# A change to a kernel

A Trainium2 kernel in raw Bass. Each change is traced through the code before it is run; then its result is given, and at the end why.

## The inputs

From the reference program:

~~~python
D_MODEL = 1024
BATCH = 1
SEQ = 256
DEPTH = 2
HEAD_DIM = 64
ROT_DIM = HEAD_DIM // 4
ROPE_THETA = 500000.0
NORM_EPS = 1e-6
MIX_WIDTH = D_MODEL
S5_WIDTH = MIX_WIDTH // 2
S5_GROUP = 16
S5_GROUPS = S5_WIDTH // S5_GROUP
S5_STATE = 64
MOBA_WIDTH = MIX_WIDTH - S5_WIDTH
MOBA_HEADS = MOBA_WIDTH // HEAD_DIM
MOBA_BLOCK = 256
MOBA_TOPK = 3
MOBA_QCHUNK = 32
EVEN_SPLITS = (S5_WIDTH, MOBA_WIDTH, MOBA_WIDTH, MOBA_WIDTH)
EVEN_PROJ = sum(EVEN_SPLITS)
RWKV_WIDTH = MIX_WIDTH // 2
RWKV_HEADS = RWKV_WIDTH // HEAD_DIM
RWKV_W_LORA = 64
RWKV_A_LORA = 64
RWKV_G_LORA = 128
RWKV_GN_EPS = 64e-5
RWKV_SPLITS = (RWKV_WIDTH, RWKV_WIDTH, RWKV_WIDTH, RWKV_W_LORA, RWKV_A_LORA, RWKV_G_LORA)
RWKV_PROJ = sum(RWKV_SPLITS)
DSA_WIDTH = MIX_WIDTH - RWKV_WIDTH
DSA_HEADS = DSA_WIDTH // HEAD_DIM
DSA_IDX_HEADS = 4
DSA_IDX_DIM = HEAD_DIM
DSA_TOPK = 256
DSA_QBLOCK = 128
DSA_SPLITS = (DSA_WIDTH, HEAD_DIM, HEAD_DIM, DSA_IDX_HEADS * DSA_IDX_DIM, DSA_IDX_DIM, DSA_IDX_HEADS)
~~~

The reference program's inputs, by name, type and shape:

~~~text
x: float32 [1, 256, 1024]
e_norm_mix: float32 [1, 1024]
e_w_in: float32 [1, 1024, 2048]
s5_a_re: float32 [1, 32, 64]
s5_a_im: float32 [1, 32, 64]
s5_log_dt: float32 [1, 32]
s5_b_re: float32 [1, 32, 64, 16]
s5_b_im: float32 [1, 32, 64, 16]
s5_c_re: float32 [1, 32, 16, 64]
s5_c_im: float32 [1, 32, 16, 64]
s5_d: float32 [1, 512]
s5_glu_w: float32 [1, 512, 512]
s5_glu_b: float32 [1, 512]
e_w_out: float32 [1, 1024, 1024]
e_norm_ffn: float32 [1, 1024]
ffn_w_gate: float32 [1, 1024, 2816]
ffn_w_up: float32 [1, 1024, 2816]
ffn_w_down: float32 [1, 2816, 1024]
o_norm_mix: float32 [1, 1024]
o_w_in: float32 [1, 1024, 2756]
rwkv_mu: float32 [1, 1792]
rwkv_w0: float32 [1, 512]
rwkv_w_up: float32 [1, 64, 512]
rwkv_a0: float32 [1, 512]
rwkv_a_up: float32 [1, 64, 512]
rwkv_g_up: float32 [1, 128, 512]
rwkv_k_k: float32 [1, 512]
rwkv_k_a: float32 [1, 512]
rwkv_r_k: float32 [1, 8, 64]
rwkv_ln_w: float32 [1, 512]
rwkv_ln_b: float32 [1, 512]
o_w_out: float32 [1, 1024, 1024]
o_norm_ffn: float32 [1, 1024]
moe_router: float32 [1, 1024, 8]
moe_w_gate: float32 [1, 8, 1024, 3584]
moe_w_up: float32 [1, 8, 1024, 3584]
moe_w_down: float32 [1, 8, 3584, 1024]
final_norm: float32 [1024]
~~~

## The kernel

This version passes the check below. Parts that the changes do not touch are left out, as marked.

~~~python
import math
from contextlib import ExitStack
import numpy as np
import concourse.bass as bass
from concourse import mybir
D, T, P = 1024, 256, 128
KD, NT = D // P, T // P
HD, HEADS = 64, 8
MW = HEADS * HD
KM = MW // P
G5, C5, N5 = 32, 16, 64
FFN, FFE, NE = 2816, 3584, 8
FB = 512
RWKV_COLS = 3 * MW + 64 + 64 + 128
# ... lines 15 to 21 stand in the diff
WARM = {"norm_in": [0, 5, 5, 5], "norm_out": [8, 12, 14, 10], "tilde": 3, "group_norm": 8,
        "routing": 3}
PAIR_SLOTS = 3
ARENA = 14120
# ... lines 26 to 91 left out
def const_layout():
    off, n = {}, 0
    for name, a in constants().items():
        off[name] = (n, a.shape[1])
# ... lines 96 to 109 left out
def trunk(nc, a, consts_dram, out):
    f32, i32 = mybir.dt.float32, mybir.dt.int32
    ALU, ACT, AX = mybir.AluOpType, mybir.ActivationFunctionType, mybir.AxisListType.X
    ADD, SUB, MUL = ALU.add, ALU.subtract, ALU.mult
    v, act_, pe_ = nc.vector, nc.scalar, nc.tensor
    ctx = ExitStack()
    def sb(name, cols, dt=f32, rows=P):
        return ctx.enter_context(nc.sbuf_tensor(name, [rows, cols], dt))
    sems = {}
    def sem(name):
        if name not in sems:
            sems[name] = ctx.enter_context(nc.semaphore(name))
        return sems[name]
# ... lines 123 to 132 left out
    with ExitStack() as views:
        ring_r, ring2_r, arena_r, yT_r = (views.enter_context(nc.sbuf_tensor(n + "_r", [P, w], f32r)) for n, w in spans)
    ring, ring2, arena, yT_flat = (sb(n, w) for n, w in spans)
    coff, ncon = const_layout()
    NFIRST = coff["perm"][0]
    con = sb("con", ncon)
    hT = sb("hT", KD * T)[:, :].rearrange("p (k t) -> p k t", k=KD)
    xnT = sb("xnT", KD * T)[:, :].rearrange("p (k t) -> p k t", k=KD)
    yT = yT_flat[:, :].rearrange("p (k t) -> p k t", k=KD)
    pcol = sb("pcol", NVEC)
    bank = [ctx.enter_context(nc.psum_tensor(f"bank{i}", [P, 512], f32)) for i in range(8)]
# ... lines 144 to 154 left out
    def slot(s, w=KD * FB):
        buf, at = (ring, s) if s < PAIR_SLOTS else (ring2, s - PAIR_SLOTS)
        return buf[:, at * KD * FB:at * KD * FB + w]
    L0, end = carve(arena, 0, [("uT", KM * T), ("qT", KM * T), ("kT", KM * T), ("V", NT * MW),
# ... lines 159 to 162 left out
    pre, end = carve(ring2, free_slots, [("xtok", NT * D), ("vecs", P), ("Bx", 512), ("Bs", 512),
# ... lines 164 to 166 left out
    s5w, end = carve(ring2, free_slots, [("rn", 2 * T), ("sn", 4 * T), ("cs", 4 * T), ("ta", 2 * T),
                                        ("tb", 2 * T), ("scan", 4 * T), ("oc", 4 * T), ("os", 4 * T)])
    assert end <= (SLOTS - PAIR_SLOTS) * KD * FB
    att, _ = carve(xnT.rearrange("p k t -> p (k t)"), 0, [("rope", 1024), ("p", 1024)])
# ... lines 171 to 195 left out
    NFFN = 7
    NRAW = [n for n in range(NB0) if nblocks[n][0] == "o_w_in"][-1]
    NH0 = 2 * (NRAW - NFFN)
    slot_sem = [sem(f"slot{i}_loaded") for i in range(SLOTS)]
    slot_of = [n if n < NFFN else 3 + (n - NFFN) % 4 for n in range(NB0)]
    loads_of = [slot_of[:n + 1].count(slot_of[n]) for n in range(NB0)]
    used_when = [(sem("u_done"), 2)] + [(sem("proj_done"), 2 * n) for n in (1, 2, 3)]
    used_when += [(sem("z_done"), 2), (sem("into_h"), 2), (sem("into_h"), 4)]
    used_when += [(sem("lo_done"), 2 * (n - NFFN) + 2) for n in range(NFFN, NRAW)]
    used_when += [(sem("odd_proj"), 6), (sem("into_h"), 10), (sem("into_h"), 12)]
# ... lines 206 to 208 left out
    def odd_ready(i):
        if i == 10 or i % 2 == 0:
            return sem("odd_proj"), i // 2 + 1
        return sem("pair_used"), H_ODD + i + 1
    def pair(h, w=2048):
        o = (h % 3) * KD * FB
        return ring_r[:, o:o + w], ring_r[:, o + 2048:o + 2048 + w]
# ... lines 216 to 233 left out
    def flat(ap):
        return ap.rearrange("p a b -> p (a b)")
    L1, end = carve(arena, 0, [("shift", 14 * T), ("draw", 8 * T), ("kd", T), ("kid", T), ("Vd", NT * HD),
# ... lines 237 to 241 left out
    sc, end = carve(ring, 0, [("lw", KM * T), ("L", KM * T), ("Em", KM * T), ("KK", KM * T), ("A", KM * T),
# ... lines 243 to 245 left out
    sc6, end = carve(ring2, (6 - PAIR_SLOTS) * KD * FB, [("Z", MW), ("U", MW), ("S", MW // 2), ("Slam", MW // 2), ("ya", MW),
# ... lines 247 to 265 left out
    WT = sc["WT"].rearrange("p (i f n) -> p i f n", i=2, f=KM)
    Sc, Slam = (sc[n].rearrange("p (f n) -> p f n", f=KM) for n in ("S", "Slam"))
# ... lines 268 to 274 stand in the diff
                               ("cnt", 4 * NE), ("oh", ITEMS * NE), ("ohx", ITEMS * NE),
                               ("off", ITEMS * NE), ("offi", ITEMS), ("slotp", NT * (ITEMS + 1)), ("gatep", NT * ITEMS), ("ef", ITEMS + 1)])
    assert end <= ARENA, end
    work_list = sb("work_list", ITEMS + 1, i32)
    mtok = MO["xtok"].rearrange("p (t d) -> p t d", t=NT)
# ... lines 280 to 291 stand in the diff
    slotp, gatep = (MO[n].rearrange("p (t i) -> p t i", t=NT) for n in ("slotp", "gatep"))
    NFC = FFE // FB
    expert_blocks = []
    for c_ in range(NFC):
        expert_blocks += [("moe_w_gate", c_), ("moe_w_up", c_)]
        if c_:
# ... lines 298 to 320 stand in the diff
    plan = []
    for b in range(NB5 + 1):
        plan.append(("s5", b))
        lo, hi = b * len(fillers) // NB5, min((b + 1) * len(fillers) // NB5, len(fillers))
        plan += fillers[lo:hi]
    ffn_steps = [({"ffn_w_gate": "gate", "ffn_w_up": "up", "ffn_w_down": "down"}[n_], c_ // FB)
# ... lines 327 to 334 left out
    def _(sp):
        s5_in = sem("s5_loaded")
        def s5_eigenvalues():
            for i, name in enumerate(["s5_a_re", "s5_a_im"]):
                for half in range(2):
                    sp.dma_start(small[i][:, N5 * half:N5 * half + N5], a[name][0]).then_inc(sem("s5_a_loaded"), 16)
            sp.dma_start(small[2][:, 0:1], a["s5_log_dt"][0].rearrange("(g o) -> g o", o=1)).then_inc(
# ... lines 342 to 353 left out
        sp.dma_start(xtok, a["x"][0].rearrange("(t p) d -> p t d", p=P)).then_inc(sem("x_loaded"), 16)
        sp.dma_start(con[:, 0:NFIRST], consts_dram[:, 0:NFIRST]).then_inc(sem("consts_loaded"), 16)
        s5_eigenvalues()
        s5_inputs()
        for n, (name, c, w) in enumerate(nblocks):
            if n == 0:
                sp.wait_ge(sem("vecs_loaded"), 16 * len(VECS))
            if n == 1:
                s5_outputs()
                sp.dma_start(con[:, NFIRST:], consts_dram[:, NFIRST:]).then_inc(sem("all_consts_loaded"), 16)
            if n in (5, 6):
                sp.wait_ge(sem("s5_out"), NB5)
                sp.wait_ge(sem("y_used"), NB5)
# ... lines 367 to 406 stand in the diff
        n_items = sp.value_load(work_list[0:1, ITEMS:ITEMS + 1], min_val=NE, max_val=ITEMS)
        with sp.If(n_items > NE):
            with sp.Fori(NE, n_items) as it:
                load_expert(it, sp.value_load(work_list[0:1, bass.ds(it, 1)], min_val=0, max_val=NE - 1))
        sp.wait_ge(sem("y_final"), NT)
        sp.dma_start(out[0].rearrange("(t p) d -> p t d", p=P), htok).then_inc(sem("out_stored"), 16)
        sp.wait_ge(sem("out_stored"), 16)
    @block.gpsimd
    def _(pool):
# ... lines 416 to 420 left out
        def link(ins):
            chain[0] += 1
            ins.then_inc(sem("pool_chain"), 1)
            pool.wait_ge(sem("pool_chain"), chain[0])
# ... lines 425 to 449 left out
        for t in range(NT):
            for dst, src in ((Kh, shf[:, 4:8, :]), (Bh, Ag)):
                for ci in range(2):
                    c = 2 * t + ci
                    cs_ = slice(CHUNK * c, CHUNK * c + CHUNK)
                    pl.tensor_tensor(dst[:, :, cs_], src[:, :, cs_],
                                     lam[:, :, c:c + 1].to_broadcast([P, KM, CHUNK]), MUL).then_inc(
# ... lines 457 to 459 left out
            pl.tensor_tensor(mk, mk, pair_mask[:, None, :].to_broadcast([P, HEADS, P]), MUL).then_inc(
# ... lines 461 to 470 left out
    def _(act):
# ... lines 472 to 480 left out
        def link(ins):
            chain[0] += 1
            ins.then_inc(sem("act_chain"), 1)
            act.wait_ge(sem("act_chain"), chain[0])
        def norm(n, h_ready):
# ... lines 486 to 490 left out
            act_.activation(rstd[:, :], ss_bank(n), ACT.Sqrt, scale=1.0 / D, bias=C("eps")).then_inc(
                sem("rms_done"), 1)
        def h0(i):
            if i >= 2:
                act.wait_ge(sem("x_T"), 1 + i)
                act_.activation(flat(hT[:, 2 * i:2 * i + 2, :]), bank[1 + i][:, :], ACT.Copy).then_inc(
# ... lines 497 to 502 left out
        for i in range(2):
            act.wait_ge(sem("u_done"), i + 1)
            act_.activation(flat(uT[:, 2 * i:2 * i + 2, :]), bank[i][:, :], ACT.Copy).then_inc(
# ... lines 506 to 538 left out
        for what, i in plan:
            if what == "s5" and i + 1 < NB5:
                tables(i + 1)
            elif what == "proj":
                act.wait_ge(sem("proj_done"), i + 1)
                dst = [flat(qT[:, 0:2]), flat(qT[:, 2:4]), flat(kT[:, 0:2]), flat(kT[:, 2:4]),
# ... lines 545 to 556 left out
        def split_hi(n, x):
# ... lines 558 to 560 left out
                act.wait_ge(sem("pair_used"), h - 2)
            src = raw_half(n, x)
            act_.activation(pair(h, src.shape[1])[0], src, ACT.Copy).then_inc(sem("hi_done"), 1)
# ... lines 564 to 573 left out
        for h in range(3, 2 * len(ffn_steps) + 3):
            kind, c = ffn_steps[(h - 4) // 2] if h >= 4 and h % 2 == 0 else ("", 0)
            if kind == "gate":
                w = min(FB, FFN - c * FB) // P
                act.wait_ge(sem("pair_used"), h - 2)
# ... lines 579 to 583 left out
            kind, c = ffn_steps[(h - 5) // 2] if h >= 5 and h % 2 == 1 else ("", 0)
# ... lines 585 to 588 left out
                    act.wait_ge(sem("pair_used"), 2 * ffn_steps.index(("down", c - 2)) + 2)
# ... lines 590 to 593 left out
        for dst, name in ((L1["WA"][0:64, :], "rwkv_w_up"), (L1["WA"][64:128, :], "rwkv_a_up"),
                          (L1["GU"], "rwkv_g_up")):
            act.dma_start(dst, a[name][0]).then_inc(sem("lora_loaded"), 16)
        for dst, name in ((L1["lnw"], "rwkv_ln_w"), (L1["lnb"], "rwkv_ln_b")):
            act.dma_start(dst, a[name][0:1, :].to_broadcast([P, MW])).then_inc(sem("lora_loaded"), 16)
# ... lines 599 to 647 left out
        def rwkv_step(u):
# ... lines 649 to 659 left out
            elif u == 4:
                act.wait_ge(*step("kk_inv"))
                act_.activation(sc["tmp"].rearrange("p (i d) -> p i d", d=HD),
                                L1["st8"][:, 0:16][:, :, None].to_broadcast([P, 16, HD]), ACT.Copy).then_inc(
# ... lines 664 to 667 left out
        def yc_copy(t):
            act.wait_ge(sem("yc_T"), t + 1)
            act_.activation(yT[:, 0:KM, t * P:t * P + P], bank[6][:, :].rearrange("p (k n) -> p k n", k=KM),
                            ACT.Copy).then_inc(sem("yc_copied"), 1)
        for t in range(NT):
# ... lines 673 to 679 left out
            for i, n in enumerate(("Vt", "Kt", "Bt", "At")):
                act.wait_ge(sem("tok_T"), 4 * t + i + 1)
                act_.activation(sc[n], bank[6 + i % 2][:, :], ACT.Copy).then_inc(sem("tok_copied"), 1)
# ... lines 683 to 685 left out
            act_.activation(sc["GV"], bank[0][:, :], ACT.Copy).then_inc(sem("GV_copied"), 1)
            act.wait_ge(sem("WT_done"), t + 1)
            act_.activation(WT[:, 1], bank[7][:, 0:T].rearrange("p (f n) -> p f n", f=KM), ACT.Copy).then_inc(
# ... lines 689 to 691 left out
            act_.activation(L1["bon"], bank[7][:, T:T + HEADS], ACT.Copy).then_inc(sem("gate_copied"), 1)
            for ci in range(2):
                c, R = 2 * t + ci, slice(CHUNK * ci, CHUNK * ci + CHUNK)
                act.wait_ge(*((sem("U_done"), c) if c else (sem("U0_done"), 1)))
                act_.activation(sc["U"][R, 0:T], Ubank[0][R, :], ACT.Copy).then_inc(sem("U_copied"), 1)
            act.wait_ge(sem("ya_done"), t + 1)
            act_.activation(sc["yb"], sc["ya"], ACT.Square).then_inc(sem("ya_squared"), 1)
            act.wait_ge(sem("gn_var"), t + 1)
# ... lines 700 to 718 stand in the diff
            for i in range(2):
                act.wait_ge(sem("xtok_T"), 2 * t + i + 1)
                act_.activation(mtok[:, t, 512 * i:512 * i + 512], bank[i][:, :], ACT.Copy).then_inc(
                    sem("xtok_copied"), 1)
        for t in range(NT):
            for i in range(2):
# ... lines 725 to 769 stand in the diff
                                   accum_out=MO["m12"][:, 8 + t:9 + t])
        link(last)
        act_.activation(MO["m12"][:, 10:12], MO["m12"][:, 8:10], ACT.Sqrt, scale=1.0 / D, bias=C("eps")).then_inc(
            sem("final_rms"), 1)
    @block.vector
    def _(dve):
        chain = [0]
        def link(ins):
            chain[0] += 1
            ins.then_inc(sem("dve_chain"), 1)
            dve.wait_ge(sem("dve_chain"), chain[0])
        for i in range(2):
            dve.wait_ge(sem("x_T"), i + 1)
            v.tensor_copy(flat(hT[:, 2 * i:2 * i + 2, :]), bank[1 + i][:, :]).then_inc(sem("x_copied"), 1)
# ... lines 784 to 816 left out
        v.tensor_tensor(fr_, t14, t15, SUB).then_inc(step("s5_angle")[0], 1)
# ... lines 818 to 849 left out
        v.tensor_tensor(pre["M2"], pre["M2"], pre["Bs"], SUB).then_inc(step("bbar_done")[0], 1)
# ... lines 851 to 866 left out
        def scans(b):
            A, B = bank[2 * (b % 2)], bank[2 * (b % 2) + 1]
# ... lines 869 to 941 left out
        def split_lo(n, x):
            h = 2 * (n - NFFN) + x
            dve.wait_ge(sem("hi_done"), h + 1)
            src = raw_half(n, x)
            hi, lo = pair(h, src.shape[1])
            v.tensor_tensor(lo, src, hi.bitcast(f32), SUB).then_inc(sem("lo_done"), 1)
# ... lines 948 to 958 left out
        for h in range(3, 2 * len(ffn_steps) + 3):
            kind, c = ffn_steps[(h - 4) // 2] if h >= 4 and h % 2 == 0 else ("", 0)
# ... lines 961 to 963 left out
                dve.wait_ge(sem("pair_used"), h - 2)
# ... lines 965 to 970 left out
            kind, c = ffn_steps[(h - 5) // 2] if h >= 5 and h % 2 == 1 else ("", 0)
# ... lines 972 to 1094 left out
        for t in range(NT):
# ... lines 1096 to 1112 left out
            for n, m in enumerate(LEVELS[1:]):
                for hh in range(2):
                    q = (t * 5 + n) * 2 + hh
                    dve.wait_ge(sem("Z_done"), q + 1)
                    v.tensor_tensor(Zm[:, 4 * hh:4 * hh + 4, :], bank[3 * hh][:, 0:T].rearrange("p (h n) -> p h n", h=4),
                                    C(f"level{m}")[:, None, :].to_broadcast([P, 4, CHUNK]), MUL).then_inc(
# ... lines 1119 to 1123 left out
                        v.tensor_tensor(half_heads("T", hh), half_heads("T", hh), bank[3 * hh + 1][:, 0:T], ADD)
# ... lines 1125 to 1163 left out
                sem("gn_var"), 1)
            dve.wait_ge(sem("gn_std"), t + 1)
            link(v.reciprocal(st8[:, 3, :], st8[:, 2, :]))
# ... lines 1167 to 1179 stand in the diff
        def cp(dst, src):
            return v.tensor_copy(dst, src)
        m12 = MO["m12"]
        dve.wait_ge(sem("logits_done"), 1)
        link(cp(flat(lg), bank[7][:, 0:NT * NE]))
        def first_max(e_out, x, m):
            link(v.tensor_reduce(m, x, AX, ALU.max))
            link(v.tensor_tensor(e_out, x, m[:, :, None].to_broadcast([P, NT, NE]), ALU.is_equal))
            link(v.tensor_tensor_scan(flat(t16), C("restart8"), flat(e_out), 0.0, MUL, ADD))
            link(v.scalar_tensor_tensor(flat(e_out), flat(t16), 1.0, flat(e_out), ALU.is_le, MUL))
        first_max(e1, lg, m12[:, 0:2])
        link(v.scalar_tensor_tensor(flat(lg), flat(e1), -3.0e38, flat(lg), MUL, ADD))
# ... lines 1192 to 1198 stand in the diff
        link(v.tensor_tensor(m12[:, 4:6], m12[:, 4:6], m12[:, 6:8], MUL))
        link(v.tensor_tensor(gate, e1, m12[:, 6:8][:, :, None].to_broadcast([P, NT, NE]), MUL))
        link(v.tensor_tensor(e2, e2, m12[:, 4:6][:, :, None].to_broadcast([P, NT, NE]), MUL))
        link(v.tensor_tensor(flat(gate), flat(gate), flat(e2), ADD))
        cnt = MO["cnt"].rearrange("p (a e) -> p a e", a=4)
        dve.wait_ge(sem("rank_done"), 1)
# ... lines 1205 to 1210 stand in the diff
        first = C("first").rearrange("p (i e) -> p i e", e=NE)
        oh, ohx = (MO[n].rearrange("p (i e) -> p i e", e=NE) for n in ("oh", "ohx"))
        sh3 = [P, ITEMS, NE]
# ... lines 1214 to 1220 stand in the diff
        link(cp(MO["ef"][:, ITEMS:ITEMS + 1], cnt[:, 2, NE - 1:NE]))
        v.tensor_copy(work_list[:, :], MO["ef"]).then_inc(sem("work_ready"), 1)
        link(v.tensor_scalar(flat(t16), flat(sel), -1.0, 4096.0, ADD, MUL))
        link(v.tensor_tensor(flat(rank), flat(rank), flat(t16), ADD))
        link(v.tensor_reduce(MO["offi"], MO["off"].rearrange("p (i e) -> p i e", e=NE), AX, ADD))
        for t in range(NT):
            link(v.tensor_tensor(ohx, oh, rank[:, t, :][:, None, :].to_broadcast(sh3), MUL))
            link(v.tensor_reduce(slotp[:, t, 0:ITEMS], ohx, AX, ADD))
            link(v.tensor_tensor(slotp[:, t, 0:ITEMS], slotp[:, t, 0:ITEMS], MO["offi"], SUB))
# ... lines 1230 to 1247 stand in the diff
                                       bank[6 + i][:, :], ADD)
            last.then_inc(sem("scattered"), 1)
# ... lines 1250 to 1293 stand in the diff
        link(v.reciprocal(m12[:, 12:14], m12[:, 10:12]))
        for t in range(NT):
            v.scalar_tensor_tensor(htok[:, t, :], htok[:, t, :], m12[:, 12 + t:13 + t], MO["gfin"], MUL,
                                   MUL).then_inc(sem("y_final"), 1)
    @block.tensor
    def _(pe):
        def loaded(n):
            pe.wait_ge(slot_sem[slot_of[n]], 16 * loads_of[n])
        pe.wait_ge(sem("consts_loaded"), 16)
        ident = C("ident")
        pe.wait_ge(sem("x_loaded"), 16)
        for k in range(KD):
            for t in range(NT):
                o = (k % 2) * T + t * P
                last = pe_.transpose(bank[1 + k // 2][:, o:o + P], xtok[:, t, k * P:k * P + P], ident)
# ... lines 1309 to 1311 left out
        pe_.transpose(bank[0][:, 0:NVEC], pre["vecs"][0:NVEC, :], ident[0:NVEC, 0:NVEC]).then_inc(
            sem("vecs_T"), 1)
# ... lines 1314 to 1334 stand in the diff
            for k in range(KD):
                if k % 2 == 0:
# ... lines 1337 to 1346 stand in the diff
                width = min(P, w.shape[2] - i * P)
                for k in range(KD):
                    last = pe_.matmul(dst(i)[0:width, :], w[:, k, i * P:i * P + width], xnT[:, k, :],
# ... lines 1350 to 1360 left out
        for m, src in enumerate((pre["Cx"], pre["Cs"])):
# ... lines 1362 to 1369 left out
        for m, src in enumerate((pre["M1"], pre["M2"])):
# ... lines 1371 to 1489 left out
        def product3(dst, w, x, start, stop):
            pe_.matmul(dst, w[0], x[0], start=start, stop=False, skip_group_check=True)
            pe_.matmul(dst, w[1], x[0], start=False, stop=False, skip_group_check=True)
            return pe_.matmul(dst, w[0], x[1], start=False, stop=stop, skip_group_check=True)
        def split_projection(n, b, x_ready, first_bank_done=None):
            w = view(n).shape[2] // P
            for x in range(2):
                pe.wait_ge(sem("lo_done"), 2 * (n - NFFN) + x + 1)
                x_ready(x)
                hi, lo = half_parts(n, x)
# ... lines 1500 to 1507 left out
                last.then_inc(sem("pair_used"), 1)
        def ffn_down(c, n):
            w = view(n).shape[1]
            pe.wait_ge(sem("hlo_done"), c + 1)
            for x in range(2):
                pe.wait_ge(sem("lo_done"), 2 * (n - NFFN) + x + 1)
                hi, lo = half_parts(n, x)
# ... lines 1515 to 1522 left out
                last.then_inc(sem("pair_used"), 1)
        nf = len(range(0, FFN, FB))
        for s, (kind, c) in enumerate(ffn_steps):
# ... lines 1526 to 1538 left out
        pe.wait_ge(sem("pair_used"), 2 * len(ffn_steps))
# ... lines 1540 to 1618 left out
        for t in range(NT):
# ... lines 1620 to 1718 left out
            for ci in range(2):
# ... lines 1720 to 1745 left out
                if c < NCH - 1:
                    for f in range(KM):
                        for j, rows in enumerate(ROWS):
                            last = pe_.matmul(bank[0][rows, HD * f:HD * f + HD], sc["Bt"][R, hcol(f, j)],
                                              sc["U"][R, jcol(f, j)], start=False, stop=(f == KM - 1),
                                              skip_group_check=True)
# ... lines 1752 to 1789 left out
        pe_.matmul(bank[6][:, 2 * NE:3 * NE], C("ones"), sel[:, 1, :], start=False, stop=True).then_inc(
# ... lines 1791 to 1795 left out
        def gather():
            for k in range(KD):
                for t in range(NT):
                    last = pe_.matmul(bank[6 + k // 4][:, (k % 4) * CAP:(k % 4) * CAP + CAP],
                                      mtok[:, t, k * P:k * P + P], onehot[:, t, :], start=(t == 0), stop=(t == 1))
# ... lines 1801 to 1872 stand in the diff
    import numpy as _np
    import concourse.bacc as _bacc
# ... lines 1875 to 1884 left out
    con = nc.dram_tensor("shape_constants", packed.shape, _mybir.dt.float32, kind="ExternalInput").ap()
# ... lines 1886 to 1889 left out
~~~

## The check

Each version is built for the chip and then run in the instruction-level simulator with its race detector on. The run must end, and the outputs must be finite and agree with the reference within bounds. A version can fail by a data race, a semaphore race, a deadlock, NaN or inf, wrong values, a read of memory that it has not written, or a refusal by the build. The simulator fills memory that was never written with NaN and refuses most reads of bytes that still belong to an earlier tile. The race detector takes semaphore waits and drains, with what follows from them, as order. Queue order serves between TensorE's matmuls and transposes, except in the row-tile case below; on another engine it does not order a compute instruction's write after an earlier compute instruction's read, whatever the distance. It also counts as data races, when nothing orders them, two engines on one PSUM bank and 32-partition quadrant, reads included; two matmuls from different row tiles of one tiling mode into one bank and quadrant; and two Pool instructions in which different Q7 cores both read or both write the same 16 partitions, the cores being counted from each operand's start partition. A wait on an engine's compute instruction covers its earlier compute instructions. Most reads of SBUF or PSUM bytes last written under another tensor's name are refused, padding included.

## Change 1, to the kernel above

~~~diff
--- before.py
+++ after.py
@@ -15,7 +15,9 @@
 ODD_COLS = RWKV_COLS + MW + HD + HD + 4 * HD + HD + 4
 CHUNK = 64
 NCH = T // CHUNK
-CAP = 128
+CAP = 96
+FM = FB - P
+QUAD = [slice(32 * i, 32 * i + 32) for i in range(4)]
 ITEMS = NE + (2 * T) // (CAP + 1)
 TOPK = 64
 SLOTS = 7
@@ -268,7 +270,7 @@
     P1 = sc["tmp"][:, 0:MW]
     Ybank, Ubank = (bank[1], bank[5]), (bank[2][:, 0:T], bank[4][:, 0:T])
     MO, end = carve(arena, 0, [("xtok", NT * D), ("htok", NT * D), ("onehot", NT * CAP),
-                               ("gated", NT * CAP), ("gatedT", T), ("silu", FB), ("H", FB),
+                               ("gated", NT * CAP), ("gatedT", T), ("silu", FM), ("H", FM),
                                ("Y", D), ("gfin", D), ("router", KD * NE),
                                ("lg", NT * NE), ("e1", NT * NE), ("e2", NT * NE), ("t16", NT * NE),
                                ("sel", NT * NE), ("gate", NT * NE), ("rank", NT * NE), ("m12", 16),
@@ -280,12 +282,8 @@
     htok = MO["htok"].rearrange("p (t d) -> p t d", t=NT)
     onehot = MO["onehot"].rearrange("p (t s) -> p t s", t=NT)
     gated = MO["gated"].rearrange("p (t s) -> p t s", t=NT)
-    in6 = (6 - PAIR_SLOTS) * KD * FB
-    xg = [ring2_r[:, in6 + KD * CAP * i:in6 + KD * CAP * i + KD * CAP].rearrange("p (k s) -> p k s", k=KD)
-          for i in range(2)]
-    in6 += 2 * KD * CAP
-    ht = [ring2_r[:, in6 + FB * 2 * i:in6 + FB * 2 * i + FB * 2].rearrange("p (b j s) -> p b j s", b=2, j=4)
-          for i in range(2)]
+    xg = yT_flat[:, 0:KD * CAP].rearrange("p (k s) -> p k s", k=KD)
+    ht = yT_flat[:, KD * CAP:KD * CAP + 2 * FM].rearrange("p (b j s) -> p b j s", b=2, j=3)
     router = MO["router"].rearrange("p (k e) -> p k e", k=KD)
     lg, e1, e2, t16, sel, gate, rank = (MO[n].rearrange("p (t e) -> p t e", t=NT) for n in (
         "lg", "e1", "e2", "t16", "sel", "gate", "rank"))
@@ -298,23 +296,13 @@
             expert_blocks.append(("moe_w_down", c_ - 1))
     expert_blocks.append(("moe_w_down", NFC - 1))
     NEB = len(expert_blocks)
-    NHE = 2 * NEB
-    EXPERT_SLOTS = [5, 3, 4]
-    assert NEB % 3 == 0
-    extra = arena[:, ARENA - KD * FB:]
-    assert end <= ARENA - KD * FB
-    def expert_place(j, peeled):
-        if peeled and j == 3:
-            return [extra[:, 0:2048], extra[:, 2048:4096]], sem("extra_loaded"), 1
-        if peeled and j == 4:
-            return [flat(hT), flat(xnT)], sem("extra2_loaded"), 2
-        turn = j if peeled and j < 3 else j - 2
-        s = EXPERT_SLOTS[turn % 3]
-        return [slot(s)[:, 0:2048], slot(s)[:, 2048:4096]], slot_sem[s], slot_of.count(s) + turn // 3 + 1
+    EXPERT_SLOTS = [5, 0, 1, 2, 6, 3, 4]
+    assert NEB % SLOTS == 0
+    def expert_place(it, j):
+        s = EXPERT_SLOTS[j % SLOTS]
+        return slot(s), slot_sem[s], 16 * (NEB // SLOTS) * it + 16 * (slot_of.count(s) + j // SLOTS + 1)
     expert_steps = [({"moe_w_gate": "gate", "moe_w_up": "up", "moe_w_down": "down"}[n_], c_)
                     for n_, c_ in expert_blocks]
-    def step_before(h):
-        return expert_steps[h // 2 - 2] if h % 2 == 0 and h >= 4 else ("", 0)
     NB5 = G5 // 2
     fillers = [("proj", i) for i in range(6)] + [("rope", i) for i in range(4)] \
         + [("attn", u) for u in range(KM * NT + 2)]
@@ -367,40 +355,31 @@
             if loads_of[n] > 1:
                 sp.wait_ge(*used_when[max(m for m in range(n) if slot_of[m] == slot_of[n])])
             sp.dma_start(view(n), src_of(name, c, w)).then_inc(slot_sem[slot_of[n]], 16)
-        def load_block(e, j, peeled=False):
+        def load_block(e, j):
             name, c = expert_blocks[j]
             m = a[name][0]
             if name == "moe_w_down":
                 src = m[bass.ds(e, 1), c * FB:c * FB + FB, :].rearrange("o (j p) n -> p (o j) n", p=P)
             else:
                 src = m[bass.ds(e, 1), :, c * FB:c * FB + FB].rearrange("o (k p) n -> p (o k) n", p=P)
-            k = src.shape[1]
-            halves, loaded, count = expert_place(j, peeled)
-            if peeled and j == 4:
-                for x in range(2):
-                    sp.dma_start(halves[x].rearrange("p (k n) -> p k n", k=k // 2),
-                                 src[:, x * k // 2:(x + 1) * k // 2, :]).then_inc(loaded, 16)
-            else:
-                s = EXPERT_SLOTS[(j if peeled and j < 3 else j - 2) % 3]
-                dst = extra if peeled and j == 3 else slot(s)
-                sp.dma_start(dst.rearrange("p (k n) -> p k n", k=k), src).then_inc(loaded, 16)
+            w, loaded, _ = expert_place(0, j)
+            sp.dma_start(w.rearrange("p (k n) -> p k n", k=src.shape[1]), src).then_inc(loaded, 16)
         def load_expert(it, e):
             for j in range(NEB):
-                sp.wait_ge(sem("lo_done"), NHE * it + NH0 + 2 * j - 4)
+                sp.wait_ge(sem("block_used"), NEB * it + j - SLOTS + 1)
                 load_block(e, j)
         sp.wait_ge(sem("lo_done"), NH0)
-        load_block(0, 0, peeled=True)
+        load_block(0, 0)
         sp.wait_ge(sem("bonus_used"), NT)
         sp.wait_ge(sem("yc_copied"), NT)
-        load_block(0, 3, peeled=True)
-        for j in (1, 2):
-            sp.wait_ge(*used_when[NRAW + j])
-            load_block(0, j, peeled=True)
-        sp.wait_ge(sem("htok_T"), 2 * NT)
-        load_block(0, 4, peeled=True)
-        for j in range(5, NEB):
-            sp.wait_ge(sem("lo_done"), NH0 + 2 * (j - 5 if j < 8 else j - 3) + 2)
-            load_block(0, j, peeled=True)
+        for j in range(1, 5):
+            load_block(0, j)
+        for j in (5, 6):
+            sp.wait_ge(*used_when[NRAW + j - 4])
+            load_block(0, j)
+        for j in range(SLOTS, NEB):
+            sp.wait_ge(sem("block_used"), j - SLOTS + 1)
+            load_block(0, j)
         with sp.Fori(1, NE) as it:
             load_expert(it, it)
         sp.wait_ge(sem("work_ready"), 1)
@@ -700,19 +679,11 @@
             act_.activation(st8[:, 2, :], st8[:, 1, :], ACT.Sqrt, scale=1.0 / HD, bias=C("gn_eps")).then_inc(
                 sem("gn_std"), 1)
         yc_copy(NT - 1)
-        def expert_hi(it, h):
-            halves, loaded, count = expert_place(h // 2, type(it) is int)
-            act.wait_ge(loaded, 16 * (NEB // 3) * it + 16 * count)
-            act.wait_ge(sem("pair_used"), NHE * it + NH0 + h - 2)
-            act_.activation(pair(NH0 + h)[0], halves[h % 2], ACT.Copy).then_inc(sem("hi_done"), 1)
         act.dma_start(router, a["moe_router"][0].rearrange("(k p) e -> p k e", p=P)).then_inc(
             sem("router_loaded"), 16)
         act.dma_start(MO["gfin"], a["final_norm"].rearrange("(o d) -> o d", o=1).to_broadcast([P, D])).then_inc(
             sem("gfin_loaded"), 16)
-        expert_hi(0, 0)
-        expert_hi(0, 1)
         norm(3, lambda i: act.wait_ge(sem("h_added"), 9 + i))
-        expert_hi(0, 2)
         act.wait_ge(sem("m12_done"), 1)
         act_.activation(MO["m12"][:, 4:6], MO["m12"][:, 2:4], ACT.Exp).then_inc(sem("m12_exp"), 1)
         for t in range(NT):
@@ -725,45 +696,42 @@
                 act.wait_ge(sem("htok_T"), 2 * t + i + 1)
                 act_.activation(htok[:, t, 512 * i:512 * i + 512], bank[2 + i][:, :], ACT.Copy).then_inc(
                     sem("htok_copied"), 1)
-        def gather_hi():
+        def gather_copy():
             for i in range(2):
-                last = act_.activation(flat(xg[0][:, 4 * i:4 * i + 4, :]), bank[6 + i][:, :], ACT.Copy)
-            last.then_inc(sem("xg_hi"), 1)
+                last = act_.activation(flat(xg[:, 4 * i:4 * i + 4, :]), bank[6 + i][:, 0:4 * CAP], ACT.Copy)
+            last.then_inc(sem("xg_copied"), 1)
+        def y_main(n):
+            act.wait_ge(sem("block_used"), NEB * n)
+            for i in range(2):
+                last = act_.activation(MO["Y"][0:CAP, FB * i:FB * i + FM], bank[4 + i][0:CAP, 0:FM], ACT.Copy)
+            last.then_inc(sem("Y_main"), 1)
+        def ht_copy(it, c):
+            act.wait_ge(sem("HT_done"), NFC * it + c + 1)
+            act_.activation(flat(ht[:, c % 2]), bank[2][:, 0:FM], ACT.Copy).then_inc(sem("ht_copied"), 1)
         act.wait_ge(sem("work_ready"), 1)
         act.wait_ge(sem("gather_done"), 1)
-        gather_hi()
+        gather_copy()
         def run_item(it, peeled=False):
-            for h in range(NHE):
-                if h == 3 and not peeled:
-                    act.wait_ge(sem("pair_used"), NHE * it + NH0)
-                    for i in range(2):
-                        last = act_.activation(MO["Y"][:, 512 * i:512 * i + 512], bank[4 + i][:, :], ACT.Copy)
-                    last.then_inc(sem("Y_copied"), 1)
-                kind, c = step_before(h)
+            if not peeled:
+                y_main(it)
+            for j, (kind, c) in enumerate(expert_steps):
                 if kind == "gate":
-                    act.wait_ge(sem("pair_used"), NHE * it + NH0 + h - 2)
-                    act.wait_ge(sem("H_done"), NFC * it + NFC + c)
-                    act_.activation(MO["silu"], bank[0][:, :], ACT.Silu).then_inc(sem("moe_silu"), 1)
-                if (kind == "gate" and c) or h == NHE - 2:
-                    c = c if kind == "gate" else NFC
-                    act.wait_ge(sem("HT_done"), NFC * it + c)
-                    act_.activation(flat(ht[0][:, (c - 1) % 2]), bank[2][:, :], ACT.Copy).then_inc(sem("ht_hi"), 1)
-                if h >= 3 or not peeled:
-                    expert_hi(it, h)
-                if h == NHE - 2:
-                    act.wait_ge(sem("gather_done"), it + 2)
-                    gather_hi()
-                    act.wait_ge(sem("gatedT_done"), it + 1)
-                    act_.activation(MO["gatedT"], bank[3][:, 0:T], ACT.Copy).then_inc(sem("gatedT_copied"), 1)
-        act.sem_inc(sem("Y_copied"), 1)
+                    act.wait_ge(sem("block_used"), NEB * it + j + 1)
+                    if c or not peeled:
+                        act.wait_ge(sem("H_done"), NFC * it + c)
+                    act_.activation(MO["silu"], bank[0][:, 0:FM], ACT.Silu).then_inc(sem("moe_silu"), 1)
+                    if c:
+                        ht_copy(it, c - 1)
+            act.wait_ge(sem("gather_done"), it + 2)
+            gather_copy()
+            act.wait_ge(sem("gatedT_done"), it + 1)
+            act_.activation(MO["gatedT"][0:CAP, :], bank[3][0:CAP, 0:T], ACT.Copy).then_inc(sem("gatedT_copied"), 1)
+            ht_copy(it, NFC - 1)
         run_item(0, peeled=True)
         n_items = act.value_load(work_list[0:1, ITEMS:ITEMS + 1], min_val=NE, max_val=ITEMS)
         with act.Fori(1, n_items) as it:
             run_item(it)
-        act.wait_ge(sem("pair_used"), NHE * n_items + NH0)
-        for i in range(2):
-            last = act_.activation(MO["Y"][:, 512 * i:512 * i + 512], bank[4 + i][:, :], ACT.Copy)
-        last.then_inc(sem("Y_copied"), 1)
+        y_main(n_items)
         act.wait_ge(sem("acc_final"), 1)
         for t in range(NT):
             last = act_.activation(MO["xtok"][:, t * D:t * D + D], htok[:, t, :], ACT.Square,
@@ -1167,13 +1135,6 @@
             link(v.tensor_tensor(yq3, yq3, st8[:, 3, :][:, :, None].to_broadcast([P, HEADS, HD]), MUL))
             dve.wait_ge(sem("p2_ready"), t + 1)
             v.tensor_tensor(sc["yq"], sc["yq"], sc["P2"], ADD).then_inc(sem("bonus_used"), 1)
-        def expert_lo(it, h):
-            dve.wait_ge(sem("hi_done"), NHE * it + NH0 + h + 1)
-            hi, lo = pair(NH0 + h)
-            v.tensor_tensor(lo, expert_place(h // 2, type(it) is int)[0][h % 2], hi.bitcast(f32), SUB).then_inc(
-                sem("lo_done"), 1)
-        expert_lo(0, 0)
-        expert_lo(0, 1)
         for i in range(4):
             add_h(i, bank[2 + i], 9 + i)
         norm(3, "o_norm_ffn")
@@ -1192,7 +1153,6 @@
         first_max(e2, lg, m12[:, 2:4])
         link(v.tensor_tensor(m12[:, 2:4], m12[:, 2:4], m12[:, 0:2], SUB))
         v.tensor_tensor(flat(sel), flat(e1), flat(e2), ADD).then_inc(sem("m12_done"), 1)
-        expert_lo(0, 2)
         dve.wait_ge(sem("m12_exp"), 1)
         link(v.tensor_scalar(m12[:, 6:8], m12[:, 4:6], 1.0, None, ADD))
         link(v.reciprocal(m12[:, 6:8], m12[:, 6:8]))
@@ -1205,6 +1165,8 @@
         cp(flat(rank), bank[6][:, 0:NT * NE])
         link(cp(cnt[:, 0, :], bank[6][:, NT * NE:NT * NE + NE]))
         link(v.tensor_scalar(cnt[:, 1, :], cnt[:, 0, :], CAP + 0.5, None, ALU.is_gt))
+        for n in range(2, -(-T // CAP)):
+            link(v.scalar_tensor_tensor(cnt[:, 1, :], cnt[:, 0, :], n * CAP + 0.5, cnt[:, 1, :], ALU.is_gt, ADD))
         link(v.tensor_tensor_scan(cnt[:, 2, :], C("ones")[:, 0:NE], cnt[:, 1, :], float(NE), MUL, ADD))
         link(v.tensor_tensor(cnt[:, 3, :], cnt[:, 2, :], cnt[:, 1, :], SUB))
         item = C("item").rearrange("p (i e) -> p i e", e=NE)
@@ -1214,7 +1176,10 @@
         link(v.tensor_tensor(oh, item, cnt[:, 3, :][:, None, :].to_broadcast(sh3), ALU.is_ge))
         link(v.tensor_tensor(ohx, item, cnt[:, 2, :][:, None, :].to_broadcast(sh3), ALU.is_lt))
         link(v.tensor_tensor(oh, oh, ohx, MUL))
-        link(v.tensor_scalar(MO["off"], MO["oh"], float(CAP), None, MUL))
+        off = MO["off"].rearrange("p (i e) -> p i e", e=NE)
+        link(v.tensor_tensor(off, item, cnt[:, 3, :][:, None, :].to_broadcast(sh3), SUB))
+        link(v.tensor_scalar(off, off, 1.0, float(CAP), ADD, MUL))
+        link(v.tensor_tensor(off, off, oh, MUL))
         link(v.tensor_tensor(oh, oh, first, ADD))
         link(v.tensor_tensor(ohx, oh, C("expert")[:, None, :].to_broadcast(sh3), MUL))
         link(v.tensor_reduce(MO["ef"][:, 0:ITEMS], ohx, AX, ADD))
@@ -1230,18 +1195,12 @@
             link(v.tensor_tensor(ohx, oh, gate[:, t, :][:, None, :].to_broadcast(sh3), MUL))
             link(v.tensor_reduce(gatep[:, t, :], ohx, AX, ADD))
         link(v.memset(slotp[:, :, ITEMS:ITEMS + 1].rearrange("p t o -> p (t o)"), -1.0))
-        dve.sem_inc(sem("H_done"), NFC)
-        dve.sem_inc(sem("scattered"), 2 * NT)
+        dve.sem_inc(sem("scattered"), NT)
         def onehots(it):
             for t in range(NT):
                 last = v.tensor_scalar(onehot[:, t, :], C("time")[:, 0:CAP], slotp[:, t, bass.ds(it, 1)], None,
                                        ALU.is_equal)
             last.then_inc(sem("onehot_ready"), 1)
-        def gather_lo():
-            for i in range(2):
-                last = v.tensor_tensor(flat(xg[1][:, 4 * i:4 * i + 4, :]), bank[6 + i][:, :],
-                                       flat(xg[0][:, 4 * i:4 * i + 4, :]).bitcast(f32), SUB)
-            last.then_inc(sem("xg_lo"), 1)
         def add_scattered(t):
             for i in range(2):
                 last = v.tensor_tensor(htok[:, t, 512 * i:512 * i + 512], htok[:, t, 512 * i:512 * i + 512],
@@ -1250,44 +1209,40 @@
         for t in range(NT):
             last = v.tensor_scalar(onehot[:, t, :], C("time")[:, 0:CAP], slotp[:, t, 0:1], None, ALU.is_equal)
         last.then_inc(sem("onehot_ready"), 1)
-        dve.wait_ge(sem("xg_hi"), 1)
-        gather_lo()
+        def y_side(n):
+            dve.wait_ge(sem("block_used"), NEB * n)
+            for i in range(2):
+                for m in range(3):
+                    last = v.tensor_copy(MO["Y"][QUAD[m], FB * i + FM:FB * i + FB],
+                                         bank[4 + i][QUAD[3], P * m:P * m + P])
+            last.then_inc(sem("Y_side"), 1)
         def run_item(it, peeled=False):
-            for h in range(NHE):
-                kind, c = step_before(h)
+            if not peeled:
+                y_side(it)
+            for j, (kind, c) in enumerate(expert_steps):
+                if kind in ("gate", "up") and c == 0 and not peeled:
+                    t = ("gate", "up").index(kind)
+                    dve.wait_ge(sem("scatter_done"), NT * it + t + 1)
+                    add_scattered(t)
                 if kind == "up":
                     dve.wait_ge(sem("moe_silu"), NFC * it + c + 1)
-                    dve.wait_ge(sem("pair_used"), NHE * it + NH0 + h - 2)
-                    v.tensor_tensor(MO["H"], MO["silu"], bank[1][:, :], MUL).then_inc(sem("H_done"), 1)
-                if (kind == "gate" and c) or h == NHE - 2:
-                    c = c if kind == "gate" else NFC
-                    dve.wait_ge(sem("ht_hi"), NFC * it + c)
-                    v.tensor_tensor(flat(ht[1][:, (c - 1) % 2]), bank[2][:, :], flat(ht[0][:, (c - 1) % 2]).bitcast(f32), SUB).then_inc(
-                        sem("ht_lo"), 1)
-                if h in (5, 7) and not peeled:
-                    t = (h - 5) // 2
-                    dve.wait_ge(sem("scatter_done"), NT * it + t + 1)
-                    add_scattered(t)
-                if h == 16:
-                    dve.wait_ge(sem("pair_used"), NHE * it + NH0 + 1)
+                    dve.wait_ge(sem("block_used"), NEB * it + j + 1)
+                    v.tensor_tensor(MO["H"], MO["silu"], bank[1][:, 0:FM], MUL).then_inc(sem("H_done"), 1)
+                if kind == "up" and c == 2:
                     onehots(it + 1)
                     for t in range(NT):
                         last = v.tensor_scalar(gated[:, t, :], C("time")[:, 0:CAP], slotp[:, t, bass.ds(it, 1)],
                                                gatep[:, t, bass.ds(it, 1)], ALU.is_equal, MUL)
                     last.then_inc(sem("gated_ready"), 1)
-                if h >= 3 or not peeled:
-                    expert_lo(it, h)
-                if h == NHE - 2:
-                    dve.wait_ge(sem("xg_hi"), it + 2)
-                    gather_lo()
         run_item(0, peeled=True)
         n_items = dve.value_load(work_list[0:1, ITEMS:ITEMS + 1], min_val=NE, max_val=ITEMS)
         with dve.Fori(1, n_items) as it:
             run_item(it)
+        y_side(n_items)
         for t in range(NT):
             dve.wait_ge(sem("scatter_done"), NT * n_items + t + 1)
             add_scattered(t)
-        dve.wait_ge(sem("scattered"), NT * n_items + 2 * NT)
+        dve.wait_ge(sem("scattered"), NT * n_items + NT)
         dve.sem_inc(sem("acc_final"), 1)
         dve.wait_ge(sem("final_rms"), 1)
         dve.wait_ge(sem("gfin_loaded"), 16)
@@ -1314,21 +1269,6 @@
         def keep_warm(b, n):
             for _ in range(n):
                 pe_.matmul(b[:, 0:2 * P], ident, con[:, 0:2 * P], start=True, stop=True)
-        def keep_warm_tiles(b):
-            rows32 = [slice(32 * i, 32 * i + 32) for i in range(4)]
-            for _ in range(2):
-                for i in range(3):
-                    pe_.matmul(b[rows32[i], 0:384], ident[:, rows32[i]], con[:, 0:384], start=True, stop=True)
-                for i in range(3):
-                    pe_.matmul(b[rows32[3], P * i:P * i + P], ident[:, rows32[3]], con[:, 0:P], start=True, stop=True)
-            for _ in range(2):
-                pe_.matmul(b[0:64, 0:384], ident[:, 0:64], con[:, 0:384], start=True, stop=True)
-                pe_.matmul(b[rows32[2], 0:384], ident[:, rows32[2]], con[:, 0:384], start=True, stop=True)
-                for i in range(3):
-                    pe_.matmul(b[rows32[3], P * i:P * i + P], ident[:, rows32[3]], con[:, 0:P], start=True, stop=True)
-            for _ in range(3):
-                for i in range(4):
-                    pe_.matmul(b[rows32[i], :], ident[:, rows32[i]], con[:, 0:512], start=True, stop=True)
         def norm(n):
             spare = bank[0 if n else 6]
             keep_warm(spare, WARM["norm_in"][n])
@@ -1337,10 +1277,7 @@
                     pe.wait_ge(sem("sq_done"), 4 * n + k // 2 + 1)
                 last = pe_.matmul(ss_bank(n), C("ones"), xnT[:, k, :], start=(k == 0), stop=(k == KD - 1))
             last.then_inc(sem("ss_done"), 1)
-            if n in (1, 2):
-                keep_warm_tiles(spare)
-            else:
-                keep_warm(spare, WARM["norm_out"][n])
+            keep_warm(spare, WARM["norm_out"][n])
         def project(n, tiles, dst):
             w = view(n)
             for i in tiles:
@@ -1801,72 +1738,84 @@
             last.then_inc(sem("gather_done"), 1)
         def scatter(t):
             for i in range(2):
-                last = pe_.matmul(bank[6 + i][:, :], MO["gatedT"][:, t * P:t * P + P],
-                                  MO["Y"][:, 512 * i:512 * i + 512], start=True, stop=True)
+                last = pe_.matmul(bank[6 + i][:, :], MO["gatedT"][0:CAP, t * P:t * P + P],
+                                  MO["Y"][0:CAP, FB * i:FB * i + FB], start=True, stop=True)
             last.then_inc(sem("scatter_done"), 1)
         keep_warm(bank[4], WARM["routing"])
         pe.wait_ge(sem("onehot_ready"), 1)
         gather()
+        def by_tokens(b, x, w, start, stop):
+            for m in range(3):
+                pe_.matmul(b[QUAD[m], 0:FM], x(m), w[:, 0:FM], start=start, stop=stop, skip_group_check=True)
+            for m in range(3):
+                last = pe_.matmul(b[QUAD[3], P * m:P * m + P], x(m), w[:, FM:FB], start=start and m == 0, stop=stop,
+                                  skip_group_check=True)
+            return last
+        def hidden(c, k, m):
+            return ht[:, c % 2, k, QUAD[m]] if k < 3 else ht[:, c % 2, m, QUAD[3]]
+        def turn_hidden(it, c):
+            pe.wait_ge(sem("H_done"), NFC * it + c + 1)
+            if c == NFC - 1:
+                pe.wait_ge(sem("ht_copied"), NFC * it + c)
+            for j in range(3):
+                last = pe_.transpose(bank[2][:, j * P:j * P + P], MO["H"][:, j * P:j * P + P], ident)
+            last.then_inc(sem("HT_done"), 1)
         def run_item(it, peeled=False):
-            def half_ready(h):
-                pe.wait_ge(sem("lo_done"), NHE * it + NH0 + h + 1)
-                return pair(NH0 + h)
-            for s, (kind, c) in enumerate(expert_steps):
-                if kind == "gate" and c == 0:
-                    pe.wait_ge(sem("xg_lo"), it + 1)
-                if kind == "gate" and c:
-                    pe.wait_ge(sem("moe_silu"), NFC * it + c)
-                if kind == "up" and c:
-                    pe.wait_ge(sem("H_done"), NFC * it + NFC + c)
+            for j, (kind, c) in enumerate(expert_steps):
+                w, loaded, count = expert_place(it, j)
+                w = w.rearrange("p (k n) -> p k n", n=D if kind == "down" else FB)
+                if kind == "gate":
+                    if c == 0:
+                        pe.wait_ge(sem("xg_copied"), it + 1)
+                    if c or not peeled:
+                        pe.wait_ge(sem("moe_silu"), NFC * it + c)
+                if kind == "up" and (c or not peeled):
+                    pe.wait_ge(sem("H_done"), NFC * it + c)
                 if kind == "down":
-                    pe.wait_ge(sem("ht_lo"), NFC * it + c + 1)
-                    if c == 0:
-                        pe.wait_ge(sem("Y_copied"), it + 1)
-                for x in range(2):
-                    hi, lo = (p.rearrange("p (k n) -> p k n", n=D if kind == "down" else FB)
-                              for p in half_ready(2 * s + x))
-                    if kind == "down":
+                    pe.wait_ge(sem("ht_copied"), NFC * it + c + 1)
+                pe.wait_ge(loaded, count)
+                if kind == "down":
+                    for k in range(4):
                         for i in range(2):
-                            cols = slice(512 * i, 512 * i + 512)
-                            for j in range(2):
-                                last = product3(bank[4 + i][:, :], [p[:, c % 2, 2 * x + j, :] for p in ht],
-                                                (hi[:, j, cols], lo[:, j, cols]),
-                                                c == 0 and x == 0 and j == 0, c == NFC - 1 and x == 1 and j == 1)
-                    else:
-                        for k in range(4):
-                            last = product3(bank[0 if kind == "gate" else 1][:, :],
-                                            (xg[0][:, 4 * x + k, :], xg[1][:, 4 * x + k, :]),
-                                            (hi[:, k, :], lo[:, k, :]), x == 0 and k == 0, x == 1 and k == 3)
-                    last.then_inc(sem("pair_used"), 1)
+                            last = by_tokens(bank[4 + i], lambda m: hidden(c, k, m), w[:, k, FB * i:FB * i + FB],
+                                             c == 0 and k == 0, c == NFC - 1 and k == 3)
+                else:
+                    for k in range(KD):
+                        last = by_tokens(bank[0 if kind == "gate" else 1], lambda m: xg[:, k, QUAD[m]], w[:, k, :],
+                                         k == 0, k == KD - 1)
+                last.then_inc(sem("block_used"), 1)
                 if c == 0 and kind in ("gate", "up") and not peeled:
                     t = ("gate", "up").index(kind)
-                    pe.wait_ge(sem("Y_copied"), it + 1)
-                    pe.wait_ge(sem("scattered"), NT * it + NT + t)
+                    if t == 0:
+                        pe.wait_ge(sem("Y_main"), it)
+                        pe.wait_ge(sem("Y_side"), it)
+                        pe.wait_ge(sem("gatedT_copied"), it)
+                    else:
+                        pe.wait_ge(sem("scattered"), NT * it + t)
                     scatter(t)
                 if kind == "up" and c == NFC - 1:
                     pe.wait_ge(sem("onehot_ready"), it + 2)
-                    pe.wait_ge(sem("scattered"), NT * it + 2 * NT)
+                    if not peeled:
+                        pe.wait_ge(sem("scattered"), NT * it + NT)
                     gather()
                     pe.wait_ge(sem("gated_ready"), it + 1)
                     for t in range(NT):
-                        last = pe_.transpose(bank[3][:, t * P:t * P + P], gated[:, t, :], ident)
+                        last = pe_.transpose(bank[3][0:CAP, t * P:t * P + P], gated[:, t, :], ident)
                     last.then_inc(sem("gatedT_done"), 1)
-                if (kind == "gate" and c) or (kind == "up" and c == NFC - 1):
-                    cc = c if kind == "gate" else NFC
-                    pe.wait_ge(sem("H_done"), NFC * it + NFC + cc)
-                    if cc == NFC:
-                        pe.wait_ge(sem("ht_lo"), NFC * it + cc - 1)
-                    for j in range(4):
-                        last = pe_.transpose(bank[2][:, j * CAP:j * CAP + CAP], MO["H"][:, j * P:j * P + P], ident)
-                    last.then_inc(sem("HT_done"), 1)
+                    turn_hidden(it, c)
+                if kind == "gate" and c:
+                    turn_hidden(it, c - 1)
         pe.sem_inc(sem("scatter_done"), NT)
         run_item(0, peeled=True)
         n_items = pe.value_load(work_list[0:1, ITEMS:ITEMS + 1], min_val=NE, max_val=ITEMS)
         with pe.Fori(1, n_items) as it:
             run_item(it)
-        pe.wait_ge(sem("Y_copied"), n_items + 1)
+        pe.wait_ge(sem("Y_main"), n_items)
+        pe.wait_ge(sem("Y_side"), n_items)
+        pe.wait_ge(sem("gatedT_copied"), n_items)
         for t in range(NT):
-            pe.wait_ge(sem("scattered"), NT * n_items + NT + t)
+            if t:
+                pe.wait_ge(sem("scattered"), NT * n_items + t)
             scatter(t)
     ctx.close()
 def kernel(**inputs):
~~~

### Trace

1. Hunks in order.
- Constants: `CAP` 128→96, `FM`=384, `QUAD` gives four 32-row slices, `ITEMS` = 8+512//97 = 13.
- Arena: `silu` and `H` become 384 wide.
- `xg` and `ht` move from `ring2_r` to `yT_flat`, in f32.
- `expert_place`: seven slots [5,0,1,2,6,3,4], one semaphore each.
- SP: loads paced by `block_used`.
- Act: hi copies removed; `gather_copy`, `y_main`, `ht_copy` added.
- DVE: lo halves removed; count and offset arithmetic altered; `y_side` added.
- PE: `keep_warm_tiles` removed; `by_tokens`, `hidden`, `turn_hidden` added; scatter and gatedT use 96 rows.

2. Sizes. `ht` ends at 768+768=1536 of yT's 2048 columns. The old arena end was at most 14120-4096. Four fields shrink by 64, 64, 128 and 128 columns, and the ITEMS fields grow by a few dozen, so `ARENA` holds. `NEB`=21 is divisible by 7. The width of `C("item")` and `C("first")` is set in omitted lines; nothing printed contradicts their following `ITEMS`.

3. Can 13 items fall short? The second item of an expert needs 97 tokens and the third needs 193, with a maximum of 256 per expert. Over 512 assignments, five extras cost at least 483 and six do not fit. 8+5=13.

4. Count arithmetic. `range(2, 3)` adds one test at 192.5 onto `cnt[1]`, so 200 tokens give 2 extras. `off` becomes (item - start + 1)*96*oh, which is 96 for the first extra and 192 for the second. It is computed before `first` is added to `oh`, so first items keep offset 0. Each instruction is linked. Column `ITEMS` of `slotp` stays -1, which covers `it + 1` = 13.

5. SP, first loads. Slot 5 waits for `lo_done` NH0, after both raw halves of block NRAW-1. Slots 0, 1, 2 and 6 follow `bonus_used` NT and `yc_copied` NT. Is scratch in `sc` or `sc6` still in use? `yc_T` lies behind `yq`, and Act's copy lies behind that, so the earlier DVE, PE and Act work is covered. The omitted Pool instructions feed those engines, as far as printed. Slots 3 and 4 wait `used_when[NRAW + 1]` and `[NRAW + 2]`, which are `into_h` 10 and 12, their last projections.

6. SP, later loads. j=7 waits `block_used` 1, and slot 5's block 0 is then finished. For it=1, j=0 the wait is 21-6=15, and the slot's previous block is index 14, finished at 15. For it=12, j=20 it is 252+14=266, after block 265. The PE count for it=1, j=0 is 48+16*(old+1), where three loads per item give exactly that. A new load follows consumption of the old one, so no two DMAs share a semaphore in flight.

7. `by_tokens`. For m=0..2 the output is `b[QUAD[m], 0:384]` with 32 stationary columns. The last 128 weight columns go to quadrant 3 at column 128m. Could `start` on quadrants 0 to 2 wipe quadrant 3? The Trainium skill's PSUM page limits the clear to the bank times the quadrants written. In quadrant 3 only m=0, k=0 starts; m=1 and m=2 find clear bits and overwrite, then accumulate from k=1. All operands use 128 contraction rows, so no different row tiles meet. The removed warm code issued the same 32-row f32 output shapes, including at partition 96.

8. Transposing H. Chunk j of 128 columns gives `ht[:, b, j, 0:96]` = hidden chunk j for 96 tokens, and columns 96..127 = hidden chunk 3 of token group j. `hidden` takes `ht[:, c % 2, k, QUAD[m]]` for k<3 and `ht[:, c % 2, m, QUAD[3]]` for k=3. Values match. All 128 rows of banks 0 and 1, columns 0:384, are written before silu and H.

9. Banks 0 and 1. Gate c waits `moe_silu` 7it+c and up c waits `H_done` 7it+c. The peeled c=0 skips both; were Act's `xtok_T` copies from those banks finished? `xg_copied` 1 comes from a later Act instruction, so yes. The same covers banks 2 and 3. `H_done` has lost its head start of 7, and its waits have dropped the extra `NFC` too.

10. Bank 2, H and ht. `turn_hidden(c-1)` follows gate c, hence down(c-2), which waited `ht_copied` 7it+c-1. The final turn, c=6, comes before down 5 and has its own wait for 7it+6. DVE overwrites H for c only after up c, behind the turn of c-1. Act overwrites ht parity c%2 only after `HT_done`, which follows down(c-2): c=6 follows down 4, and the next item's c=0 follows down 6.

11. Does `xg` or `ht` clobber yT while it is read? Both writes come after `gather_done` 1, behind the PE output projection. Later `gather_copy` writes follow the gather issued after up 6, the last reader of xg. Writer and reader both use the name `yT_flat`.

12. Banks 4 and 5 are read by two engines together after `block_used` NEB*n. `y_main` reads `[0:CAP, 0:FM]`, quadrants 0 to 2; `y_side` reads `QUAD[3]` only. The skill's PSUM page says different quadrants of one bank run clean. The Y pieces are disjoint and fill 96×1024. PE waits `Y_main` and `Y_side` it before scatter(0), well before down 0 rewrites the banks. `y_side` is a 32-partition copy into quadrants 0..2 with one input; no two-SBUF-input hazard arises.

13. Banks 6 and 7. In item 1 scatter(0) follows the `xg_copied` 2 wait. Scatter(1) waits `scattered` 3 = 2 head start + 1. The gather waits 4. At the end DVE waits 2n+2: 2+2(n-1)+2 agrees. `scatter_done` also starts at 2, and item 1 waits 3 and 4. Four 96-column groups total 384 and finish one after another, so their starts lose no partial sum.

14. Deadlock at an item's end. PE after up 6 needs `onehot_ready` it+2 and `gated_ready` it+1, both given by DVE at up 2. Act finishes ht_copy(5), then takes gather, gatedT and ht_copy(6) in PE's order. `turn_hidden(6)` needs H 7 and copy 6, and the PE work that both wait for is already issued. At the next start, Act and DVE wait 21·it, while PE reaches it without them. DVE's add for t=1 precedes its H at c=0, and PE issues scatter(1) right after up 0 with `scattered` already met. No cycle.

15. Buffers onehot, gated, gatedT. DVE rewrites onehot after `block_used` of up 2, behind the earlier gather. Act writes gatedT rows 0:96 after the scatters that read it. Bank 3 is rewritten after PE has waited `gatedT_copied` it. K=96 scatter reads only rows 0:96, all written.

16. The removed hi/lo instructions took `hi_done` and `pair_used` waits with them. Those guarded ring pairs, now plain DMA slots under step 5. `gfin` and `router` land at new arena offsets, but their DMA is still issued after `yc_copy(NT - 1)`. The names printed as removed have no printed use left.

17. Weighing. No fault was found. The riskiest new access is the shared reading of banks 4 and 5, closed by the quadrant split `[0:CAP, ...]` against `QUAD[3]`; next is the early DMA into slots 0 to 2, closed by `sp.wait_ge(sem("yc_copied"), NT)`. Residual doubt rests on omitted constants and Pool lines. The forecast is a pass.

Verdict before the run: it passes the check (chance of passing: 83 in 100).

### Result

The version passed the check. It also gave the right result on a Trainium2 chip.

## Why change 1 passed

A near version deadlocked:

~~~text
DeadlockException: Deadlock detected!
simulate(): machine quiescent with 15 timeline(s) still parked — deadlock:
  Core 0: DVE waits for PE, PE waits for DVE.
  The program has branches, so an instruction said to be still to come may never run.
  Core 0: DVE is stuck at I-2874 (TensorTensor, kernel.py:1205): scatter_done (Sem246) is 3 and must be >= 4. PE I-8247 (Matmult, kernel.py:1740) adds 1 on each pass of its loop, and PE is stuck in that loop at I-8305; 3 more instructions would add to it.
[cut]
~~~

From that version to this one:

~~~diff
--- before.py
+++ after.py
@@ -1196,4 +1196,5 @@
             link(v.tensor_reduce(gatep[:, t, :], ohx, AX, ADD))
         link(v.memset(slotp[:, :, ITEMS:ITEMS + 1].rearrange("p t o -> p (t o)"), -1.0))
+        dve.sem_inc(sem("scattered"), NT)
         def onehots(it):
             for t in range(NT):
~~~

The count of `scattered` could most easily have broken. The change cuts `dve.sem_inc(sem("scattered"), 2 * NT)` to `NT`, and the remaining head start pays for an item that adds nothing: the peeled item 0 calls no `add_scattered`, yet the waits are written for the full item number.

With `NT` = 2, item 1 of PE waits `NT * it + t` = 3 before `scatter(1)`. The head start of 2 plus the one increment of `add_scattered(0)` gives 3. The gather then waits 4, and DVE's last wait is 2n+2 = 2 + 2(n-1) + 2.

The near version lacks `dve.sem_inc(sem("scattered"), NT)`. After `add_scattered(0)` the semaphore holds 1, so PE stops at 3 and never issues `scatter(1)`. Meanwhile `scatter_done` has 2 from `pe.sem_inc(sem("scatter_done"), NT)` and 1 from `scatter(0)`. That is the message: it is 3 and must be >= 4, at DVE's TensorTensor, likely the first add of `add_scattered(1)`. The message does not print PE's own wait; the code gives it.

The deciding rule comes from the code: head start plus every earlier increment must reach the wait. Both the simulator and the chip run passed with the line.

The trace in hindsight. The forecast was right. Step 13 decided it: "3 = 2 head start + 1", with the gather's 4 and the final 2n+2, all of which recount correctly.

Step 14 is false at "with `scattered` already met". In item 1 only 2 is there beforehand, and the third comes from `add_scattered(0)`, which nothing makes finish before PE reaches its wait. There is still no cycle, since that add waits only for `scatter_done` 3, from `scatter(0)`.

Step 2 rested on the left-out widths of `item` and `first`, step 5 on unseen Pool lines. The passes leave no failure there for the inputs run.

To carry over. When a peeled first pass skips an increment that later waits count, recompute the head start and add up the first looped trip and the final wait; check that each wait between two engines is met before the other engine blocks on work that comes behind that wait.
